# A change to a kernel

A Trainium2 kernel in raw Bass. Each change is traced through the code before it is run; then its result is given, and at the end why.

## The inputs

From the reference program:

~~~python
D_MODEL = 1024
BATCH = 1
SEQ = 1024
DEPTH = 2
GRID_W = 64
CTX_LEN = 256
N_HEADS = 8
N_KV_HEADS = 2
HEAD_DIM = 64
GROUP = N_HEADS // N_KV_HEADS
ATTN_W = N_HEADS * HEAD_DIM
KV_W = N_KV_HEADS * HEAD_DIM
SHORT_W = 512
SHORT_K = 3
CONF_W = 512
CONF_K = 31
N_BRANCH = 3
Q_BLOCK = 128
ROPE_THETA = 10000.0
RMS_EPS = 1e-6
LN_EPS = 1e-5
SPLIT_SIZES = (ATTN_W, KV_W, KV_W, ATTN_W,
               SHORT_W, SHORT_W, SHORT_W, SHORT_W,
               CONF_W, CONF_W, CONF_W,
               N_BRANCH * D_MODEL)
D_IN = sum(SPLIT_SIZES)
K_LO = ATTN_W
V_HI = ATTN_W + 2 * KV_W
kernel_name = "hybrid_gqa_shortconv_conformer_dit_block"
_drawn_inputs = setup_inputs
def setup_inputs(seed: int = 0) -> dict:
    key = jax.random.key(seed)
    ks = jax.random.split(key, 24)
    f32 = jnp.float32
    beta = (8.0 * DEPTH) ** -0.25
    def nrm(k, shape, scale):
        return jax.random.normal(k, shape, f32) * scale
    return {
        "x": nrm(ks[0], (BATCH, SEQ, D_MODEL), 1.0),
        "c": nrm(ks[1], (BATCH, D_MODEL), 1.0),
        "ctx": nrm(ks[2], (BATCH, CTX_LEN, D_MODEL), 1.0),
        "c_ctx": nrm(ks[3], (D_MODEL,), 1.0),
        "w_mod": nrm(ks[4], (DEPTH, D_MODEL, 3 * D_MODEL), D_MODEL ** -0.5),
        "b_mod": nrm(ks[5], (DEPTH, 3 * D_MODEL), 0.02),
        "w_in": nrm(ks[6], (DEPTH, D_MODEL, D_IN), D_MODEL ** -0.5),
        "q_gain": 1.0 + nrm(ks[7], (DEPTH, HEAD_DIM), 0.02),
        "k_gain": 1.0 + nrm(ks[8], (DEPTH, HEAD_DIM), 0.02),
        "w_proj_attn": nrm(ks[9], (DEPTH, ATTN_W, D_MODEL), beta * ATTN_W ** -0.5),
        "w_short_conv": nrm(ks[10], (DEPTH, SHORT_K, SHORT_W), SHORT_K ** -0.5),
        "w_proj_short": nrm(ks[11], (DEPTH, SHORT_W, D_MODEL), beta * SHORT_W ** -0.5),
        "w_conf_dw": nrm(ks[12], (DEPTH, CONF_K, CONF_W), CONF_K ** -0.5),
        "b_conf_dw": nrm(ks[13], (DEPTH, CONF_W), 0.02),
        "conf_ln_g": 1.0 + nrm(ks[14], (DEPTH, CONF_W), 0.02),
        "conf_ln_b": nrm(ks[15], (DEPTH, CONF_W), 0.02),
        "w_proj_conf": nrm(ks[16], (DEPTH, CONF_W, D_MODEL), beta * CONF_W ** -0.5),
        "b_proj_conf": nrm(ks[17], (DEPTH, D_MODEL), 0.02),
        "w_out": nrm(ks[18], (DEPTH, D_MODEL, D_MODEL), beta * D_MODEL ** -0.5),
        "post_ln_g": 1.0 + nrm(ks[19], (DEPTH, D_MODEL), 0.02),
        "post_ln_b": nrm(ks[20], (DEPTH, D_MODEL), 0.02),
    }
def setup_inputs(seed=0):
    import zlib
    import numpy as np
    out = dict(_drawn_inputs(seed))
    spreads = {}
    factors = {'ctx': 8.0,
     'c_ctx': 6.027,
     'b_mod': 6.147,
     'q_gain': 8.0,
     'k_gain': 8.0,
     'b_conf_dw': 8.0,
     'conf_ln_g': 58.661,
     'conf_ln_b': 53.441,
     'b_proj_conf': 35.364}
    for name, (base, spread) in spreads.items():
        noise = np.random.default_rng([zlib.crc32(name.encode()), seed]).standard_normal(out[name].shape)
        drawn = base * np.exp(spread * noise) if base else spread * noise
        out[name] = __import__('jax').numpy.asarray(drawn.astype(out[name].dtype))
    for name, factor in factors.items():
        out[name] = (out[name] * factor).astype(out[name].dtype)
    return out
~~~

## The kernel

This version passes the check below. Parts that the changes do not touch are left out, as marked.

~~~python
from contextlib import ExitStack
import numpy as np
import concourse.bass as bass
from concourse import mybir
F32 = mybir.dt.float32
F32R = mybir.dt.float32r
ACT = mybir.ActivationFunctionType
ALU = mybir.AluOpType
AX_X = mybir.AxisListType.X
P = 128
D = 1024
KD = D // P
LAT, CTX = 1024, 256
TALL = LAT + CTX
# ... lines 15 to 20 left out
KW = W3 // P
# ... lines 22 to 43 left out
I_QKV, I_G, I_ZA, I_CONF, I_SHORT, I_ZC, I_M, I_OUT, NJ = 0, 6, 30, 34, 42, 58, 62, 86, 102
# ... lines 45 to 57 left out
TB = (3072, 3584)
# ... lines 59 to 76 left out
def half_bank(l, h, f):
    return TB[f % 2] if h == 0 else SLOT[(J0[l] + I_OUT + 2 * KD - 2) % 2]
# ... lines 79 to 108 left out
def chunks_until(n):
# ... lines 110 to 112 left out
    return chunk_base(l) + sum(g <= i - I_G for g, _, _ in gate_chunks(l))
# ... lines 114 to 164 left out
def fill_table(l):
# ... lines 166 to 169 left out
    cols = [m for _, _, m in gate_chunks(l) for _ in range(24)]
# ... lines 171 to 194 left out
def build(nc, hT_in, cvec, wmod0, wmod, w8, w4, vecs, gains, rope, ident_in, outT):
    with ExitStack() as ctx:
        def sem(name):
            return ctx.enter_context(nc.semaphore(name))
# ... lines 199 to 211 left out
        HALF = KD * B5
        Uh = at("Uh", [P, KD, TALL], F32R, rU)
        Ul = at("Ul", [P, KD, TALL], F32R, rU + HALF)
# ... lines 215 to 272 left out
        ones = small("ones", [P, P])
# ... lines 274 to 289 left out
        PS = ctx.enter_context(nc.psum_tensor("PS", [P, 4096], F32))
# ... lines 291 to 294 left out
        def tbank(f, n):
            return PS[:, TB[f % 2]:TB[f % 2] + n]
        def slot(par, T):
            return PS[:, SLOT[par]:SLOT[par] + T]
# ... lines 299 to 304 left out
        s_m0col = sem("first_mod_column")
# ... lines 306 to 313 left out
        s_ones = sem("s_ones")
# ... lines 315 to 366 left out
        s_ya = sem("y_attn_ready")
# ... lines 368 to 372 left out
        s_yc = sem("y_conf_ready")
# ... lines 374 to 398 left out
        def _(sp):
# ... lines 400 to 422 left out
            for l in range(DEPTH):
# ... lines 424 to 431 left out
                def load_mod(turn, ks):
                    if turn > 0:
                        sp.wait_ge(s_wmu, KD * turn)
                    for k in ks:
                        sp.dma_start(wmB[k][:], wmod[turn, k]).then_inc(s_wmb, 16)
# ... lines 437 to 461 left out
                def load_ya(i):
# ... lines 463 to 466 left out
                    else:
                        sp.wait_ge(s_ya, KW * l + i - 1)
# ... lines 469 to 474 left out
                    elif q > 1:
                        load_gate(q)
                    if q == 3:
                        load_ya(0)
                        load_ya(1)
                    if q in (5, 6):
                        load_ya(q - 3)
                src = hT_in if l == 0 else hT1
                if l > 0:
                    sp.wait_ge(s_hst, 16 * 2 * KD)
                for g in range(2):
                    c0, w = group(l, g)
                    for j in range(KD):
                        for n in ([0, 1] if g == j == 0 else [g * KD + j + 1]):
                            if n < 2 * KD and not is_kept(j0 + I_OUT + n):
                                load(j0 + I_OUT + n)
                        if j >= 2:
                            sp.wait_ge(s_z, KD * (2 * l + g) + j - 1)
                        elif g == 0:
                            sp.wait_ge(s_gp, N_G * (l + 1) - 1 + j)
                        sp.dma_start(e[2 + j % 2][:, c0:c0 + w], src[j][:, c0:c0 + w]).then_inc(s_hin[j], 16)
                if l + 1 < DEPTH:
                    for n in range(j0 + NJ, J0[l + 1] + 2):
                        load(n)
            c0, w = group(DEPTH - 1, 0)
            for j in range(KD):
                sp.wait_ge(s_hn, KD * 2 * (DEPTH - 1) + j + 1)
                sp.dma_start(outT[j][:, c0:c0 + w], Z[0][:, j, :w]).then_inc(s_outst, 16)
            c0, w = group(DEPTH - 1, 1)
            for h, (x, m) in enumerate(halves(DEPTH - 1)):
                for j in range(KD):
                    sp.wait_ge(s_hn, KD * (2 * (DEPTH - 1) + 1 + h) + j + 1)
                    sp.dma_start(outT[j][:, c0 + x:c0 + x + m], Z[1][:, j, x:x + m]).then_inc(s_outst, 16)
            sp.wait_ge(s_outst, 16 * 3 * KD)
        @block.gpsimd
        def _(pool):
            latest = [0]
            def split_half(n, a):
                hi, lo = split_of(n)
                w, par, nh = wide(tile_of(n)[1]), n % 2, n // 2
                if n < 2:
                    pool.wait_ge(wland[par], 16)
                s = slice(a * w // 2, (a + 1) * w // 2)
                nc.gpsimd.tensor_copy(hi[:, s], wraw[par][:, s]).then_inc(whi[par], 1)
                pool.wait_ge(whi[par], nh * 2 + (a + 1))
                nc.gpsimd.tensor_tensor(lo[:, s], wraw[par][:, s],
                                        hi[:, s].bitcast(F32), ALU.subtract).then_inc(wsplit[par], 1)
            def split(n):
                latest[0] = n
                l, i = tile_of(n)
                par, nh = n % 2, n // 2
                pool.wait_ge(wland[par], nh * 16 + 16)
                if l == DEPTH - 1 and i >= I_OUT:
                    wait_job(pool, J0[l] + (I_M if i < I_OUT + 2 else I_OUT) - 1)
                elif n >= 2:
                    if is_gate(n - 2):
                        pool.wait_ge(f_done, chunks_until(n - 2))
                    else:
                        wait_job(pool, n - 2)
                for a in range(2):
                    split_half(n, a)
            def table(turn, g, dst, tab):
                pool.wait_ge(s_rope, 32 * (turn + 1))
                pool.wait_ge(s_gain, 16 * (turn + 1))
                nc.gpsimd.tensor_tensor(
                    dst[:, :TALL].rearrange("p (t c) -> p t c", c=P),
                    tab[:].rearrange("p (t c) -> p t c", c=P),
                    gain[:, g:g + 1, :].broadcast_to([P, NTOK, P]), ALU.mult).then_inc(s_tab, 1)
            nc.gpsimd.memset(ones[:], 1.0 / D).then_inc(s_ones, 1)
            nc.gpsimd.memset(mhalf[:], -0.5).then_inc(s_ones, 1)
            nc.gpsimd.memset(eps[:], LN_EPS).then_inc(s_ones, 1)
            nc.gpsimd.memset(csilu[:], 0.0).then_inc(s_ones, 1)
            pool.wait_ge(s_ones, 4)
            for a in range(2):
                for n in range(2):
                    split_half(n, a)
            for l in range(DEPTH):
                j0 = J0[l]
                T = TL[l]
                def rms(n):
# ... lines 555 to 564 stand in the diff
                    split(j0 + 4)
                    rms(1)
                else:
                    split(j0 + 2)
                    rms(0)
                    split(j0 + 3)
                    rms(1)
                    split(j0 + 4)
                split(j0 + 5)
                rms(2)
                split(j0 + 6)
                rms(3)
                rms(4)
                split(j0 + 7)
                units = att_units(l)
                ub = unit_base(l)
                def double(un):
                    pool.wait_ge(wsplit[latest[0] % 2], latest[0] // 2 * 2 + 2)
                    pool.wait_ge(s_qlo, ub + un + 1)
                    nc.gpsimd.tensor_copy(qT[un % 2][HD:P], qT[un % 2][0:HD].bitcast(F32)).then_inc(s_qd, 1)
                    pool.wait_ge(s_qd, ub + un + 1)
                def refill(key):
                    for g in done_tiles(l, key):
                        split(j0 + I_G + g + 2)
                refill(("a", 0))
                refill(("a", 1))
                double(0)
                refill(("a", 2))
                refill(("a", 3))
                for i in range(3):
                    refill(("p", i))
                double(1)
                refill(("p", 3))
                for un, kt in steps_of(l):
                    v, short = q_next(l, un, kt), units[un][3] == 2
                    if v is not None and not short:
                        double(v)
                    if short or kt < 6:
                        refill((un, kt))
                    elif kt >= 8:
                        for x in ((6, 7, 8) if kt == 8 else (kt,)):
                            refill((un, x))
                    if v is not None and short:
                        double(v)
                refill(("e", 0))
                refill(("e", 1))
                for n in range(I_ZA + 2, I_CONF + 2):
                    split(j0 + n)
                pool.wait_ge(s_yaf, KW * (l + 1))
                for c0, n, who in segs(T):
                    nc.gpsimd.memset(hc[:, :, CPAD * who + c0:CPAD * (who + 1) + c0], 0.0).then_inc(s_pad, 1)
                nc.gpsimd.memset(hc[:, :, CPAD * (who + 1) + c0 + n:CPAD * (who + 2) + c0 + n],
                                 0.0).then_inc(s_pad, 1)
                for n in range(I_CONF + 2, I_CONF + 6):
                    split(j0 + n)
                    if l + 1 < DEPTH:
                        t = n - I_CONF - 2
                        if t == 0:
                            pool.wait_ge(s_yaf, KW * (l + 1))
                        if t >= 2:
                            pool.wait_ge(s_tabst[t % 2], 16)
                        table(1, t, e[4 + t % 2], (cosT, sinT)[t % 2][1])
                for n in range(j0 + I_CONF + 6, J0[l + 1] + 2 if l + 1 < DEPTH else j0 + I_OUT + KD):
                    split(n)
        @block.tensor
        def _(pe):
            mmul = nc.tensor.matmul
            def products(n, T, k, hi, lo, first, last, which=(0, 1, 2), c0=0, s0=0, part=None):
                at = SLOT[n % 2] + s0
                w_hi, w_lo = split_of(n)
                for c, m in chunks(T) if part is None else part:
                    for a in which:
                        w, x = ((w_hi, hi), (w_lo, hi), (w_hi, lo))[a]
                        ins = mmul(PS[:, at + c:at + c + m], w[:, k * P:(k + 1) * P], x[:, k, c0 + c:c0 + c + m],
                                   start=(first and a == 0), stop=(last and a == 2))
                return ins
            def passes(T):
                whole = [(c, m) for c, m in chunks(T) if m == 512]
                rest = [(c, m) for c, m in chunks(T) if m < 512]
                return [x for x in (whole, rest) if x]
            def job(n, T, hi, lo, before_k=None, c0=0):
                K = wide(tile_of(n)[1]) // P
                par = n % 2
                if jobs_of(n) > 1:
                    pe.wait_ge(sfree[par], jobs_of(n) - 1)
                for turn, part in enumerate(passes(T)):
# ... lines 651 to 658 stand in the diff
                def high(n, k):
                    if k % 4 == 0:
                        pe.wait_ge(wsplit[n], k // 4 + 1)
                    pe.wait_ge(s_ufp, k + 1)
                    products(n, TALL, k, Uh, Ul, k == 0, False, (0, 1))
                def low(n, k):
                    pe.wait_ge(s_u, k + 1)
                    return products(n, TALL, k, Uh, Ul, False, k == KD - 1, (2,))
                for b in range(NB):
                    k = 2 * b
                    if b + 1 < NB:
                        high(0, k)
                        high(1, k)
                        first_sums(b + 1)
                        low(0, k)
                        low(1, k)
                        first_columns(b + 1)
                        high(0, k + 1)
                        high(1, k + 1)
                        low(0, k + 1)
                        low(1, k + 1)
                    else:
                        for n in range(2):
                            high(n, k)
                            high(n, k + 1)
                            low(n, k)
                            low(n, k + 1).then_inc(mm[n], 1)
            def job_begun(n):
                par = n % 2
                pe.wait_ge(sfree[par], jobs_of(n) - 1)
                for k in range(KD):
                    if k % 4 == 0:
                        pe.wait_ge(wsplit[par], n // 2 * 2 + k // 4 + 1)
                    products(n, GRP, k, Uh, Ul, k == 0, k == KD - 1)
            def job_ended(n, T, before_k):
                par = n % 2
                for turn, part in enumerate(passes(T - GRP)):
                    for k in range(KD):
                        if turn == 0:
                            before_k(k)
                        ins = products(n, T - GRP, k, Uh, Ul, k == 0, k == KD - 1, c0=GRP, s0=GRP, part=part)
                ins.then_inc(mm[par], 1)
            def piece_wait(f):
                if f >= 2:
                    wait_piece(pe, f - 2)
            def turn_piece(l, op, i, srcs):
                f, c, n = pieces(l, op)[i]
                piece_wait(f)
                for t in range(n // P):
                    ins = nc.tensor.transpose(tbank(f, n)[:, t * P:(t + 1) * P], srcs(c // P + t), ident[:])
                ins.then_inc(t_done, 1)
            def stat(l, op, src, which=(0, 1, 2)):
                for f, c, n in [p for i, p in enumerate(pieces(l, op)) if i in which]:
                    piece_wait(f)
                    mmul(tbank(f, n), ones[:], src[:, c:c + n], start=True, stop=True).then_inc(t_done, 1)
            def mod_cols(row, turn):
                pe.wait_ge(s_modrow, turn + 1)
                for m in range(4):
                    ins = nc.tensor.transpose(PS[:, TB[0] + m * P:TB[0] + (m + 1) * P],
                                              row[:, m * P:(m + 1) * P], ident[:])
                ins.then_inc(s_modtr, 1)
            def mod_rows(turn):
                pe.wait_ge(s_wmb, 16 * KD * (turn + 1))
                for k in range(0, KD, 2):
                    for q in range(4):
                        ins = mmul(PS[32 * q:32 * q + 32, TB[1]:TB[1] + 512], csilu[:, k + q // 2, :],
                                   wmB[k + q // 2][:, q % 2 * 512:q % 2 * 512 + 512],
                                   start=(k == 0), stop=(k == KD - 2))
                ins.then_inc(s_wmu, KD)
            def first_sums(b):
                for part in range(2):
                    pe.wait_ge(s_wm[2 * b + part], 16)
                    for k in range(KD):
                        q = k % 4
                        ins = mmul(PS[32 * q:32 * q + 32, TB[0] + part * BW:TB[0] + (part + 1) * BW], csilu[:, k, :],
                                   wmA[2 * b + part][:, k, :], start=(k < 4), stop=(k >= 4))
                ins.then_inc(s_m0sum, 1)
            def first_columns(b):
                pe.wait_ge(s_m0row, b + 1)
                for m in range(2 * BW // P):
# ... lines 739 to 748 stand in the diff
                xb = chunk_base(l)
                def to_tokens(op, i):
                    n = QKV_OPS.index(op)
                    pe.wait_ge(s_fc, 6 * l + n + 1)
                    turn_piece(l, op, i, lambda t: fc[n % 2][:, t * P:(t + 1) * P])
                def to_keys(i):
                    pe.wait_ge(s_kd, l + 1)
                    turn_piece(l, O_KT, i, lambda t: kd[:, t * P:(t + 1) * P])
                def tokens_inside(op, ks):
                    def hook(k):
                        if k in ks and ks.index(k) < len(pieces(l, op)):
                            to_tokens(op, ks.index(k))
                    return hook
# ... lines 762 to 772 stand in the diff
                    if 4 <= k < 7 and k - 4 < len(pieces(l, O_Q3)):
                        to_tokens(O_Q3, k - 4)
# ... lines 775 to 781 stand in the diff
                    job_begun(j0 + 1)
                    pe.wait_ge(f_free, chunk_base(l))
                    job_ended(j0, TALL, lambda k: pe.wait_ge(s_u, KD * 2 * l + k + 1))
                    job_ended(j0 + 1, T, tokens_inside(O_K, (3, 4, 6)))
                    job(j0 + 2, T, Uh, Ul, tokens_inside(O_Q0, (2, 3, 5)))
                    job(j0 + 3, T, Uh, Ul, keys_inside)
                job(j0 + 4, T, Uh, Ul, tokens_inside(O_Q1, (2, 3, 5)))
                job(j0 + 5, TALL, Uh, Ul, tokens_q23_inside)
                def gate_matmul(n, x, r, c, m):
                    k, a = divmod(r, 3)
                    if r == 0:
                        pe.wait_ge(wsplit[n % 2], n // 2 * 2 + 2)
                        if x >= 2:
                            pe.wait_ge(f_free, x - 1)
                    w, u = ((wh, Uh), (wl, Uh), (wh, Ul))[a]
                    ins = mmul(PS[:, FB[x % 2]:FB[x % 2] + m], w[n % 2][:, k * P:(k + 1) * P], u[:, k, c:c + m],
                               start=(r == 0), stop=(r == 23))
                    if r == 23:
                        ins.then_inc(f_done, 1)
                def gate_slice(key):
                    for pos in range(*FILL[l][key]):
                        g, c, m = gate_chunks(l)[pos // 24]
                        gate_matmul(j0 + I_G + g, xb + pos // 24, pos % 24, c, m)
                units = att_units(l)
                ub, sb = unit_base(l), step_base(l)
                order = steps_of(l)
                def q_fill(un):
                    t, g, _, _ = units[un]
                    at = q_place(l, un)
                    if un < 2:
                        pe.wait_ge(s_q, 4 * l + 2 * un + 2)
                        if ub > 0:
                            pe.wait_ge(pt_free[un], PT[l, 0, un][1])
                    else:
                        pe.wait_ge(s_exp, 4 * (ub + (un if at == S0 else LAT // P * NKV)))
                        pe.wait_ge(s_qlo, ub + un)
                    for a in range(2):
                        ins = nc.tensor.transpose(PS[:, at + a * P:at + (a + 1) * P],
                                                  qo[:, t, (2 * g + a) * P:(2 * g + a + 1) * P], ident[:])
                    ins.then_inc(s_qt, 1)
                def scores(un, h):
                    _, g, k0, nk = units[un]
                    pe.wait_ge(s_qd, ub + un + 1)
                    s0 = score_at(h, nk)
                    before = 4 * (ub + un) + (0 if with_bank(l, un, 0) else h)
                    if before > 0:
                        pe.wait_ge(s_exp, before)
                    for c, m in chunks(nk * P):
                        for a in range(2):
                            ins = mmul(PS[:, s0 + c:s0 + c + m], qT[un % 2][:, a, h * P:(h + 1) * P],
                                       kT[:, g, k0 * P + c:k0 * P + c + m], start=(a == 0), stop=(a == 1))
                    ins.then_inc(s_s, 1)
                def turn_probs(un, kt):
                    bank, n = PT[l, un, kt]
                    if n > 0:
                        pe.wait_ge(pt_free[bank], n)
                    if (un, kt) == (0, 1):
                        pe.wait_ge(s_qlo, ub + 2)
                    for h in range(4):
                        ins = nc.tensor.transpose(PS[:, PT0[bank] + h * P:PT0[bank] + (h + 1) * P],
                                                  Pr[:, un % 2, h, kt * P:(kt + 1) * P], ident[:])
                    ins.then_inc(pt_done[bank], 1)
                def pv(step):
                    un, kt = order[step]
                    _, g, k0, nk = units[un]
                    bank, n = PT[l, un, kt]
                    b = (sb + step) % 3
                    pe.wait_ge(pt_free[bank], n + 1)
                    if kt == 0 and ub + un > 0:
                        pe.wait_ge(s_o, ub + un)
                    for a, x in enumerate((PTh, PTl)):
                        ins = mmul(PS[:, O0:O0 + 512], Vt[:, k0 + kt, g, :], x[b][:],
                                   start=(kt == 0 and a == 0), stop=(kt == nk - 1 and a == 1))
                    if kt == nk - 1:
                        ins.then_inc(s_pv, 1)
                def next_q(un, kt):
                    v = q_next(l, un, kt)
                    if v is not None:
                        q_fill(v)
                wait_slot(pe, j0 + 4)
                gate_slice(("a", 0))
                gate_slice(("a", 1))
                to_tokens(O_V, 0)
                to_tokens(O_V, 1)
                q_fill(0)
                gate_slice(("a", 2))
                to_tokens(O_V, 2)
                gate_slice(("a", 3))
                wait_slot(pe, j0 + 5)
                pe.wait_ge(s_kv, 2 * l + 1)
                for h in range(4):
                    scores(0, h)
                    if h == 3:
                        for f, _, _ in pieces(l, O_V):
                            wait_piece(pe, f)
                        q_fill(1)
                    gate_slice(("p", h))
                pe.wait_ge(s_kv, 2 * (l + 1))
                for step, (un, kt) in enumerate(order):
                    nk = units[un][3]
                    if kt == 0:
                        pe.wait_ge(s_pn, 4 * (ub + un + 1))
                    turn_probs(un, kt)
                    if nk > 2:
                        next_q(un, kt)
                    if un + 1 < len(units):
                        for h in heads_at(nk, kt):
                            scores(un + 1, h)
                    if step >= 2:
                        pv(step - 2)
                    gate_slice((un, kt))
                    if nk == 2:
                        next_q(un, kt)
                pv(len(order) - 2)
                pv(len(order) - 1)
                gate_slice(("e", 0))
                gate_slice(("e", 1))
                pe.wait_ge(s_o, ub + len(units))
                pe.wait_ge(f_free, xb + len(gate_chunks(l)))
                for i in range(I_ZA, I_CONF + 1):
                    job(j0 + i, T, Uh, Ul)
                for i in range(I_CONF + 1, I_ZC):
                    turn, half = divmod(i - I_CONF - 1, 2)
                    if l == 0 and turn < 4:
                        if half == 0:
                            mod_rows(turn)
                        else:
                            mod_cols(modrow, turn)
                    job(j0 + i, T, Uh, Ul)
                job(j0 + I_ZC, T, Uh, Ul)
                job(j0 + I_ZC + 1, T, Uh, Ul)
                job(j0 + I_ZC + 2, T, Uh, Ul)
                if l == 0:
                    pe.wait_ge(s_mod, 4)
                def mean_inside(k):
                    if k in (2, 3, 5):
                        pe.wait_ge(s_csum, 6 * l + 1)
# ... lines 919 to 925 stand in the diff
                    before = None
                    if q == 0:
                        pe.wait_ge(s_yb, KW * (l + 1))
# ... lines 929 to 937 stand in the diff
                        if (j, k) == mean_job:
                            pe.wait_ge(s_csum, 6 * l + 3)
                            stat(l, O_OMEAN[0], e[4])
                        if (j, k) == var_job:
                            pe.wait_ge(s_csum, 6 * l + 4)
                            stat(l, O_OVAR[0], e[5])
                    return hook
                nxt = l + 1 < DEPTH
                c0, w = group(l, 0)
                n0 = j0 + I_OUT
                for n, ks in ((n0, range(6)), (n0 + 1, (0, 1)), (n0, (6,)), (n0 + 1, (2, 3)), (n0, (7,)),
                              (n0 + 1, range(4, KD))):
                    par = n % 2
                    for k in ks:
                        if k == 0:
                            pe.wait_ge(sfree[par], jobs_of(n) - 1)
                        if k in (0, KD // 2):
                            pe.wait_ge(wsplit[par], n // 2 * 2 + 2 * k // KD + 1)
                        pe.wait_ge(s_mg, KD * l + k + 1)
                        ins = products(n, w, k, Mh[l], Ml[l], k == 0, k == KD - 1)
                    if k == KD - 1:
                        ins.then_inc(mm[par], 1)
                for j in range(2, KD):
                    job(j0 + I_OUT + j, w, Mh[l], Ml[l])
                c0, w = group(l, 1)
                for j in range(KD):
                    job(j0 + I_OUT + KD + j, w, Mh[l], Ml[l], sums_inside((0, 3), (2, 4) if nxt else (3, 1), j), c0)
                def last_mean():
                    pe.wait_ge(s_csum, 6 * l + 5)
                    stat(l, O_OMEAN[1], e[4])
                if nxt:
                    wait_slot(pe, j0 + NJ - 2)
                    pe.wait_ge(s_u, 2 * KD)
                    for i in range(N_PRE):
                        for r in range(24):
                            if (i, r) == (0, 20):
                                last_mean()
                            if (i, r) == (5, 0):
                                pe.wait_ge(s_csum, 6 * l + 6)
                                stat(l, O_OVAR[1], e[5])
                            gate_matmul(J0[l + 1] - N_PRE + i, chunk_base(l + 1) - N_PRE + i, r, 0, GRP)
                else:
                    (f, c, n), = pieces(l, O_OMEAN[1])
                    piece_wait(f)
                    pe.wait_ge(s_csum, 6 * l + 5)
                    mmul(tbank(f, n), ones[:], e[4][:, c:c + n], start=True, stop=False)
                    pe.wait_ge(s_z, KD * (2 * l + 2))
                    mmul(tbank(f, n), ones[:], Z[1][:, KD - 1, :n], start=False, stop=True).then_inc(t_done, 1)
                    (f, c, n), = pieces(l, O_OVAR[1])
                    piece_wait(f)
                    for h, (x, m) in enumerate(halves(l)):
                        if h == 1:
                            wait_slot(pe, j0 + I_OUT + 2 * KD - 2)
                        at = half_bank(l, h, f)
                        for j in range(KD):
                            pe.wait_ge(s_lsq, 20 * l + KW + KD * (1 + h) + j + 1)
                            ins = mmul(PS[:, at:at + m], ones[:], e[j % 4][:, c + x:c + x + m],
                                       start=(j == 0), stop=(j == KD - 1))
                            if j < KD - 4:
                                ins.then_inc(s_lacc, 1)
                        ins.then_inc(t_done, 1)
        @block.scalar
        def _(act):
            fn = nc.scalar.activation
            act.dma_start(craw[:], cvec).then_inc(s_c, 16)
            act.dma_start(ident[:], ident_in).then_inc(s_id, 16)
            act.dma_start(vec[:], vecs).then_inc(s_vec, 16)
            act.wait_ge(s_c, 16)
            act.wait_ge(s_ones, 4)
            fn(csilu[:, :, 0:2], craw[:], ACT.Silu).then_inc(s_csilu, 1)
            def u_high_float(l, j, src, dst, c0, w):
                for a, m, who in segs(TALL):
                    lo, hi = max(a, c0), min(a + m, c0 + w)
                    if lo < hi:
                        ins = fn(dst[:, lo:hi], src[:, lo - c0:hi - c0], ACT.Identity,
                                 scale=mod[:, l, KD + j, who:who + 1], bias=mod[:, l, j, who:who + 1])
                ins.then_inc(s_um[0], 1)
            for j in range(KD):
                if j % 2 == 0:
                    act.wait_ge(s_m0, j // 2 + 1)
# ... lines 1018 to 1020 left out
                fn(Uh[:, j, :], hL[j][:], ACT.Copy).then_inc(s_ufp, 1)
            for l in range(DEPTH):
# ... lines 1023 to 1056 left out
                def gate_out(key):
                    for chunk in done_chunks(l, key):
# ... lines 1059 to 1064 left out
                        fn(stg[x % 2][:, :m], PS[:, FB[x % 2]:FB[x % 2] + m], ACT.Copy).then_inc(f_free, 1)
# ... lines 1066 to 1086 left out
                def q_hi(un):
                    at = q_place(l, un)
                    act.wait_ge(s_qt, ub + un + 1)
                    for b in range(2):
                        ins = fn(qT[un % 2][0:HD, 0].rearrange("p (a b q) -> p a b q", a=2, b=2)[:, :, b],
                                 PS[b * HD:(b + 1) * HD, at:at + 256].rearrange("p (a q) -> p a q", a=2),
                                 ACT.Copy, scale=HD ** -0.5)
                    ins.then_inc(s_qhi, 1)
                def exps(un, h):
# ... lines 1096 to 1099 left out
                    fn(Pr[:, g, h, :nk * P], PS[:, s0:s0 + nk * P], ACT.Exp, bias=nm[:, m:m + 1],
                       accum_out=rs[:, g, h:h + 1]).then_inc(s_exp, 1)
                def o_copy(un):
                    act.wait_ge(s_pv, ub + un + 1)
                    fn(ob[HD:P], PS[HD:P, O0:O0 + 512], ACT.Copy).then_inc(s_oc, 1)
# ... lines 1105 to 1115 left out
                before = None
                for step, (un, kt) in enumerate(steps_of(l)):
# ... lines 1118 to 1120 left out
                    fn(PTh[(sb + step) % 3][:], PS[:, PT0[bank]:PT0[bank] + 512], ACT.Copy).then_inc(pt_hi[bank], 1)
                    v = q_next(l, un, kt)
                    if nk > 2 and v is not None:
# ... lines 1124 to 1129 left out
                    if before is not None:
                        gate_out(before)
                    before = (un, kt)
                    if nk == 2 and kt == 1:
                        gate_out(before)
                        before = None
                        if v is not None:
                            q_hi(v)
                o_copy(len(units) - 1)
                if before is not None:
                    gate_out(before)
# ... lines 1141 to 1236 left out
                def scaled(g, j):
# ... lines 1238 to 1242 left out
                    for a, m, who in segs(T):
                        lo, hi = max(a, c0), min(a + m, c0 + w)
                        if lo < hi:
                            ins = fn(e[j % 2][:, lo:hi], PS[:, SLOT[n % 2] + lo - c0:SLOT[n % 2] + hi - c0], ACT.Copy,
# ... lines 1247 to 1266 left out
                def next_u(g, p):
# ... lines 1268 to 1272 left out
                    for j in (2 * p, 2 * p + 1):
                        act.wait_ge(s_um[j % 2], KD // 2 * (1 + g) + p + 1)
                        fn(Uh[:, j, c0:c0 + w], e[2 + j % 2][:, c0:c0 + w], ACT.Copy).then_inc(s_ufp, 1)
                def early_gate(i):
                    x = chunk_base(l + 1) - N_PRE + i
                    act.wait_ge(f_done, x + 1)
                    fn(stgP[i][:], PS[:, FB[x % 2]:FB[x % 2] + GRP], ACT.Copy).then_inc(f_free, 1)
# ... lines 1280 to 1317 left out
                else:
# ... lines 1319 to 1337 left out
                    def half_root(h):
# ... lines 1339 to 1341 left out
                        fn(e[4][:, c0 + x:c0 + x + m], PS[:, at:at + m], ACT.Sqrt, bias=eps[:]).then_inc(s_std, 1)
# ... lines 1343 to 1358 left out
        def _(dve):
            st = Steps(dve, c_dve)
            tt, stt, ts = nc.vector.tensor_tensor, nc.vector.scalar_tensor_tensor, nc.vector.tensor_scalar
            def mod_row(row, bank, turn):
                dve.wait_ge(s_wmu, KD * (turn + 1))
                nc.vector.tensor_copy(row[:], PS[:, bank:bank + 512]).then_inc(s_modrow, 1)
# ... lines 1365 to 1367 left out
            def mod_col(turn):
                l, part = ((0, 2), (1, 0), (1, 1), (1, 2))[turn]
                dve.wait_ge(s_modtr, turn + 1)
                cols = PS[:, TB[0]:TB[0] + 512].rearrange("p (m a q w) -> p a q m w", m=4, a=2, q=2, w=32)
# ... lines 1372 to 1379 left out
            def first_row(b):
                dve.wait_ge(s_m0sum, b + 1)
                nc.vector.tensor_copy(modrowA[:], PS[:, TB[0]:TB[0] + 2 * BW]).then_inc(s_m0row, 1)
            def first_column(b):
                nj = BW // P
                dve.wait_ge(s_m0col, b + 1)
                cols = PS[:, TB[1] + 4 * nj * b:TB[1] + 4 * nj * (b + 1)].rearrange("p (a j w) -> p a j w", a=2, w=2)
# ... lines 1387 to 1404 left out
            for j in range(KD):
# ... lines 1406 to 1410 left out
                tt(Ul[:, j, :], hL[j][:], Uh[:, j, :].bitcast(F32), ALU.subtract).then_inc(s_u, 1)
                if j + 2 < KD:
                    (first_row, first_column)[j % 2](j // 2 + 1)
            for l in range(DEPTH):
# ... lines 1415 to 1480 left out
                def q_lo(un):
# ... lines 1482 to 1484 left out
                    for b in range(2):
                        ins = stt(lo[:, :, b], PS[b * HD:(b + 1) * HD, at:at + 256].rearrange(
                            "p (a q) -> p a q", a=2), HD ** -0.5, hi[:, :, b].bitcast(F32), ALU.mult, ALU.subtract)
                    ins.then_inc(s_qlo, 1)
                def maxes(un, h):
# ... lines 1490 to 1493 left out
                    nc.vector.reduce_max(nm[:, m:m + 1], PS[:, s0:s0 + nk * P], AX_X, negate=True).then_inc(s_nm, 1)
# ... lines 1495 to 1502 left out
                def o_out(un):
                    t, g, _, _ = units[un]
                    dve.wait_ge(s_oc, ub + un + 1)
                    dst = qo[:, t, g * 4 * HD:(g + 1) * 4 * HD].rearrange("p (a q) -> p a q", q=P)
                    hi, lo = (x.rearrange("p (a b q) -> p a b q", a=2, b=2)
                              for x in (PS[0:HD, O0:O0 + 512], ob[HD:P]))
# ... lines 1509 to 1520 left out
                for step, (un, kt) in enumerate(steps_of(l)):
# ... lines 1522 to 1525 left out
                    tt(PTl[b][:], PS[:, PT0[bank]:PT0[bank] + 512], PTh[b][:].bitcast(F32),
# ... lines 1527 to 1533 left out
                    if nk > 2 and v is not None:
# ... lines 1535 to 1538 left out
                    if nk == 2 and v is not None:
# ... lines 1540 to 1549 left out
                def conv_taps(count):
                    for s in range(tap_at[0], tap_at[0] + count):
# ... lines 1552 to 1559 left out
                    tap_at[0] += count
                if l == 0:
                    mod_row(modrow, TB[1], 0)
                dve.wait_ge(s_pad, sum(len(segs(t)) + 1 for t in TL[:l + 1]))
                for i in range(KW):
# ... lines 1565 to 1567 left out
                    for c0, m, who in segs(T):
                        ins = tt(hc[:, i, CPAD * (1 + who) + c0:CPAD * (1 + who) + c0 + m],
                                 PS[:, SLOT[1] + c0:SLOT[1] + c0 + m], e[0][:, c0:c0 + m], ALU.mult)
# ... lines 1571 to 1580 left out
                    if l == 0 and i < 3:
                        mod_row(modrow, TB[1], i + 1)
# ... lines 1583 to 1587 left out
                for i in range(KW):
# ... lines 1589 to 1591 left out
                    for c0, m, who in segs(T):
                        ins = tt(e[1][:, SPAD * (1 + who) + c0:SPAD * (1 + who) + c0 + m],
                                 PS[:, SLOT[1] + c0:SLOT[1] + c0 + m], e[0][:, c0:c0 + m], ALU.mult)
# ... lines 1595 to 1643 left out
                def attn_lo(i):
                    dve.wait_ge(s_yah, KW * l + i + 1)
                    tt(YAl[l][:, i, :T], e[i % 2][:, :T], YAh[l][:, i, :T].bitcast(F32), ALU.subtract).then_inc(s_ya, 1)
                def conf_lo(i):
                    dve.wait_ge(s_ych, KW * l + i + 1)
                    tt(Yl[:, i, :T], cv[:, i, :T], Yh[:, i, :T].bitcast(F32), ALU.subtract).then_inc(s_yc, 1)
# ... lines 1650 to 1721 left out
                def next_u(g, p):
# ... lines 1723 to 1727 left out
                    for j in (2 * p, 2 * p + 1):
                        dve.wait_ge(s_ufp, KD * (1 + g) + j + 1)
                        tt(Ul[:, j, c0:c0 + w], e[2 + j % 2][:, c0:c0 + w], Uh[:, j, c0:c0 + w].bitcast(F32),
# ... lines 1731 to 1782 left out
def _tiles(w):
    K, N = w.shape
    return np.ascontiguousarray(w.reshape(K // P, P, N // P, P).transpose(2, 1, 0, 3)).reshape(N // P, P, K)
def _cols(v):
    return v.reshape(-1, P).T
def _rope():
# ... lines 1789 to 1795 left out
    c = np.concatenate([c, np.ones((CTX, HD))], 0)
    s = np.concatenate([s, np.zeros((CTX, HD))], 0)
    both = np.stack([np.concatenate([x, x], 1) for x in (c, s)]).astype(np.float32)
# ... lines 1799 to 1839 left out
~~~

## The check

Each version is built for the chip and then run in the instruction-level simulator with its race detector on. The run must end, and the outputs must be finite and agree with the reference within bounds. A version can fail by a data race, a semaphore race, a deadlock, NaN or inf, wrong values, a read of memory that it has not written, or a refusal by the build. The simulator fills memory that was never written with NaN and refuses most reads of bytes that still belong to an earlier tile.

## Change 1, to the kernel above

~~~diff
--- before.py
+++ after.py
@@ -555,10 +555,10 @@
                     pool.wait_ge(s_ms, l * 5 + n + 1)
                     nc.gpsimd.tensor_tensor(rstd[:, n % 2], ms[:, n % 2], mhalf[:], ALU.pow).then_inc(s_rstd, 1)
                 if l == 0:
+                    split(j0 + 2)
                     table(0, 0, e[0], cosT[0])
+                    split(j0 + 3)
                     table(0, 1, e[1], sinT[0])
-                    split(j0 + 2)
-                    split(j0 + 3)
                     rms(0)
                     table(0, 2, e[4], cosT[0])
                     table(0, 3, e[5], sinT[0])
@@ -651,8 +651,8 @@
                     for k in range(K):
                         if turn == 0 and k % (K // 2) == 0 and not is_kept(n):
                             pe.wait_ge(wsplit[par], n // 2 * 2 + k // (K // 2) + 1)
-                        if turn == 0 and before_k is not None:
-                            before_k(k)
+                        if before_k is not None:
+                            before_k(k + turn * K)
                         ins = products(n, T, k, hi, lo, k == 0, k == K - 1, c0=c0, part=part)
                 ins.then_inc(mm[par], 1)
             def first_jobs():
@@ -739,10 +739,17 @@
                     at = TB[1] + 2 * (2 * BW // P * b + m)
                     ins = mmul(PS[:, at:at + 2], modrowA[:, m * P:(m + 1) * P], rows2[:], start=True, stop=True)
                 ins.then_inc(s_m0col, 1)
+            def keep_busy(count):
+                for _ in range(count):
+                    mmul(PS[:, 1024:1024 + P], ones[:], ones[:], start=True, stop=True)
+            pe.wait_ge(s_ones, 1)
+            keep_busy(10)
             pe.wait_ge(s_csilu, 1)
             first_sums(0)
+            keep_busy(5)
             pe.wait_ge(s_sel, 1)
             first_columns(0)
+            keep_busy(13)
             for l in range(DEPTH):
                 j0 = J0[l]
                 T = TL[l]
@@ -762,11 +769,14 @@
                 def tokens_kq0_inside(k):
                     if 1 <= k < 4:
                         to_tokens(O_K, k - 1)
-                    if k >= 5:
+                    if 5 <= k < KD:
                         to_tokens(O_Q0, k - 5)
                 def keys_inside(k):
                     if k in (2, 3, 5):
                         to_keys((2, 3, 5).index(k))
+                def keys_behind(k):
+                    if k in (KD, KD + 3, KD + 6):
+                        to_keys((k - KD) // 3)
                 def tokens_q23_inside(k):
                     if 1 <= k < 4 and k - 1 < len(pieces(l, O_Q2)):
                         to_tokens(O_Q2, k - 1)
@@ -775,7 +785,7 @@
                 if l == 0:
                     first_jobs()
                     job(j0 + 2, T, Uh, Ul, tokens_kq0_inside)
-                    job(j0 + 3, T, Uh, Ul, lambda k: k >= 5 and to_keys(k - 5))
+                    job(j0 + 3, T, Uh, Ul, keys_behind)
                 else:
                     pe.wait_ge(f_free, chunk_base(l) - 1)
                     job_begun(j0)
@@ -919,7 +929,7 @@
                         stat(l, O_CMEAN, e[4], ((2, 3, 5).index(k),))
                 job(j0 + I_ZC + 3, T, Uh, Ul, mean_inside)
                 def var_inside(k):
-                    if k >= 1:
+                    if 1 <= k < KW:
                         pe.wait_ge(s_csum, 6 * l + 2)
                         stat(l, O_CVAR, e[5], (k - 1,))
                 for q in range(N_G):
@@ -929,9 +939,9 @@
                     if q == 2:
                         before = var_inside
                     if q == 8:
-                        before = lambda k: pe.wait_ge(s_ya, KW * l + k + 1)
+                        before = lambda k: k < KW and pe.wait_ge(s_ya, KW * l + k + 1)
                     if q == 16:
-                        before = lambda k: pe.wait_ge(s_yc, KW * l + k + 1)
+                        before = lambda k: k < KW and pe.wait_ge(s_yc, KW * l + k + 1)
                     job(j0 + I_M + q, T, *((YAh[l], YAl[l]) if q // 8 == 1 else (Yh, Yl)), before)
                 def sums_inside(mean_job, var_job, j):
                     def hook(k):
~~~

### Trace

1. The hunks in order.
 - Pool, `l == 0`: `split(j0 + 2)` and `split(j0 + 3)` move ahead of `table(0, 0, e[0], ...)` and `table(0, 1, e[1], ...)` respectively. Touches wraw, the hi/lo weight tiles, `wsplit`, `s_tab`, e[0], e[1].
 - `job`: `before_k` is called in every pass, with `k + turn * K`.
 - New `keep_busy(10)`, `(5)`, `(13)`: matmuls into `PS[:, 1024:1152]`, reading `ones`, behind a new `pe.wait_ge(s_ones, 1)`.
 - `tokens_kq0_inside`: second branch bounded by `KD`. New `keys_behind` for job j0+3 of layer 0.
 - `var_inside` and the q == 8 and q == 16 lambdas: bounded by `KW`.

2. `keep_busy` operands. `ones` is [P, P], written by `nc.gpsimd.memset(ones[:], 1.0 / D).then_inc(s_ones, 1)`. Both operands are the same tile, so the dtypes agree. The output is 128 columns of fp32, 512 bytes at column 1024, which is the start of bank 2 (512 columns per bank), so it stays in one bank. Legal for a matmul.

3. Is `ones` complete when `s_ones` reaches 1? Pool issues four memsets, each adding 1: ones, mhalf, eps, csilu. The Trainium skill's GPSIMD page has every core take the instructions from its queue in order, and an instruction complete only once all eight cores are done. Memset 2 therefore cannot complete before memset 1, and the first increment belongs to `ones`. All increments come from one engine, and nothing clears the semaphore in the printed lines. The value 1 has one possible source.

4. Does another engine touch bank 2 during these matmuls? `first_row` reads `TB[0]` = 3072 (bank 6), and `first_column` reads `TB[1]` = 3584 (bank 7). ACT at this stage computes csilu and Uh from SBUF. The first job outputs are drained only after `mm` increments at the end of `first_jobs`, which PE issues after all 28 dummies. No neighbour in the bank.

5. Could the dummies leave bad accumulation bits? Suppose a slot covers column 1024: the next real write there is `products(n, TALL, k, Uh, Ul, k == 0, ...)` with `start=(first and a == 0)`. Start clears the bits of the bank and overwrites. The Trainium skill's PSUM page also says that matmuls complete in program order, so the dummy sums are gone before the accumulation. `first_sums` and `first_columns` use banks 6 and 7, whose bits a start in bank 2 does not clear. The second dummy group sits between `first_sums(0)` and `first_columns(0)`; neither has an open group across it. Harmless.

6. `job` passes. With T = 1280, pieces of 512, 512 and 256 give two passes: turn 0 calls hooks 0..7, turn 1 calls 8..15 for K = 8. With K = 4 the calls are 0..3, then 4..7. At T = 1024 there is one pass. Each hook needs a test for the new arguments.
 - `tokens_inside`: `k in ks`, with ks at most 6. Nothing new.
 - `tokens_q23_inside`: `1 <= k < 4` and `4 <= k < 7`. Bounded; this matters because `job(j0 + 5, TALL, ...)` has two passes in both layers.
 - `tokens_kq0_inside`: k = 5, 6, 7 give Q0 pieces 0, 1, 2; k = 8 is stopped by `5 <= k < KD`.
 - `keys_inside` and `mean_inside`: only (2, 3, 5), all below K in turn 0 for the former. For `mean_inside` with K = 8 they fall in turn 0; had K been 4, k = 5 would never have occurred in the passing code, and all three pieces are needed, so K = 8 there.
 - `var_inside`: a merge job has K = 4 = KW, so k = 1, 2, 3 give pieces 0, 1, 2 as before; 4..7 do nothing.
 - The q == 8 and q == 16 lambdas: k = 0..3 wait for KW*l+1 .. KW*l+4; at k = 4 the `and` stops before the wait. Without that bound the wait would ask for more increments than the layer gives.
 - `sums_inside`: equality with (0,3), (2,4) or (3,1); an argument of 8 or more matches none.
 `job_ended` has its own turn test and is unchanged.

7. `keys_behind`. It needs turn 1 in layer 0. T there is `TL[0]`; its line is left out, but layer 1 still runs j0 and j0+5 over TALL, context included, so layer 0 must carry 1280 columns. Calls at k = 8, 11, 14 give `to_keys(0)`, `to_keys(1)`, `to_keys(2)`. The three pieces of 512, 512, 256 are each issued once, before `ins.then_inc(mm[par], 1)`. The order K, Q0, KT, Q1 over jobs j0+2, j0+3, j0+4 stays, so the alternation of the two TB banks by f holds.

8. Can the later transposes deadlock? Between the old place (turn 0, k = 5, 6, 7) and the new one, PE issues only products with no wait: the `wsplit` waits stand at turn 0, k = 0 and 4. Each call waits for `s_kd` and `wait_piece(f - 2)`, as before. The consumers get `t_done` before job j0+3 finishes, also as before. A consumer that needed `mm` of j0+3 first would already have hung. No cycle is added.

9. Pool reorder. `split(2)` waits `wland[0]` for 32, then job 0; `split(3)` waits for job 1. Does job 0 or 1 need table 0 or 1? `first_jobs` waits on wsplit 1 and 2 (from `split_half` earlier), `s_ufp` and `s_u`, and through `first_sums` and `first_columns` on `s_wm` and `s_m0row`; the printed ACT and DVE loops that make Uh and Ul use hL and mod, not e[0] or e[1]. Tables come into use on the K pieces, which PE makes in job 2, and job 2 needs only split 2. Table 1 then waits for job 1, which completes without any table. No cycle in these lines.

10. Does the reorder drop an ordering? A reader of e[0] that relied on the `wsplit` of `split(j0 + 2)` alone would lose its edge. `table` signals through `s_tab`, and tables 2 and 3 came after the splits in the old order too, so the `wsplit` of those two splits did not cover them. The K readers' waits are left out and are not guessed at. The weight overwrite keeps its guard `wait_job(pool, n - 2)`. The tables' writes only move later, which cannot break a write-after-read that held earlier.

11. Weighing. Every printed hook is bounded against the new arguments, and the dummy matmuls write a bank that is idle and then restarted. The riskiest new access is PE reading `ones` after `s_ones` reaches 1, closed by the first memset's in-order increment. The leftover doubt is the unprinted `s_tab` waits. The forecast is a pass.

Verdict before the run: it passes the check (chance of passing: 85 in 100).

### Result

The version passed the check. It also gave the right result on a Trainium2 chip.

## Why change 1 passed

A near version failed with a data race:

~~~text
PsumBankConflict: PSUM bank conflict (core 0): DVE READ(PS) and the earlier PE WRITE(PS) both use PSUM bank 7, partitions 0-31, and nothing orders them: the earlier instruction is PE instruction #44 and engine DVE is only synchronized with PE instructions through #35.
Prior Instruction I-2784 :  PE Matmult out=[dt.float32@PS_set+3840:[[4096, 128], [1, 128]]] in=[dt.float32@ones_156_set:[[128, 128], [1, 128]], dt.float32@ones_156_set:[[128, 128], [1, 128]]] start_tensor_calc=True stop_tensor_calc=True tile_size=(128, 128) tile_position=(0, 0) 
[cut]
~~~

From that version to this one:

~~~diff
--- before.py
+++ after.py
@@ -742,5 +742,5 @@
             def keep_busy(count):
                 for _ in range(count):
-                    mmul(PS[:, TB[1] + 256:TB[1] + 256 + P], ones[:], ones[:], start=True, stop=True)
+                    mmul(PS[:, 1024:1024 + P], ones[:], ones[:], start=True, stop=True)
             pe.wait_ge(s_ones, 1)
             keep_busy(10)
~~~

The change could most easily have broken in the bank that the dummy matmuls write. `keep_busy(13)` follows `first_columns(0)` on PE with no wait between. DVE's `first_column` waits `s_m0col`, which the last `first_columns` matmul raises, and then reads `PS[:, TB[1] + 4 * nj * b:...]` in bank 7. That wait orders DVE behind the column matmuls but says nothing of the dummies after them. The line that keeps it right is `mmul(PS[:, 1024:1024 + P], ones[:], ones[:], ...)`. Column 1024 opens bank 2, while the DVE reads here are in banks 6 and 7.

The near version wrote `TB[1] + 256` = 3840, also bank 7, at columns that the columns' result does not use. Its message names PE instruction #44 writing `PS_set+3840` against a DVE read, with DVE synchronized through #35. With BW = 256 (inferred; its line is left out), 10 + 16 + 5 + 4 = 35 matmuls end at the last column matmul. #44 is then likely the ninth of the 13, and the read likely `first_column`.

The rule is in the message and the Trainium skill's PSUM page: two engines on one bank and quadrant must be ordered, even at disjoint columns.

The trace in hindsight. The forecast was right. Step 4 decided it: it sets the dummies in bank 2 against `first_row` in bank 6 and `first_column` in bank 7. Step 11 names PE's read of `ones` as the riskiest access; the near run shows that the choice of bank was the one that breaks, and step 4 had closed it.

Recounted: 28 dummies; `split(2)` waits `wland[0]` for 32; `keys_behind` fires at 8, 11 and 14.

Step 7 inferred `TL[0]` = 1280, and step 10 left the `s_tab` waits open, both on left-out lines. The pass settles these for the simulator, and the right result on a chip agrees for that run.

To carry over. When filler matmuls are added behind a matmul whose semaphore releases a VectorE read, check that their PSUM bank, not just their columns, differs from the bank being read, because that semaphore does not cover the later writes.
